# A change to a kernel

A Trainium2 kernel in raw Bass. Each change is traced through the code before it is run; then its result is given, and at the end why.

## The inputs

From the reference program:

~~~python
D_MODEL = 1024
BATCH = 1
SEQ = 2048
DEPTH = 1
MIX_WIDTH = D_MODEL
ATT_WIDTH = MIX_WIDTH // 2
CONV_WIDTH = MIX_WIDTH - ATT_WIDTH
ATT_HEADS = 4
ATT_DH = ATT_WIDTH // (2 * ATT_HEADS)
ATT_VH = 2 * ATT_DH
CONV_GROUPS = 8
CONV_K = 3
D_FF = ((8 * D_MODEL // 3 + 255) // 256) * 256
N_BUCKETS = 32
MAX_DISTANCE = 128
Q_BLOCK = 128
EPS = 1e-6
IN_WIDTH = 3 * ATT_WIDTH + 3 * CONV_WIDTH
kernel_name = 'hybrid_diffattn_shortconv_encoder'
_drawn_inputs = setup_inputs
def setup_inputs(seed: int = 0) -> dict:
    key = jax.random.key(seed)
    ks = jax.random.split(key, 20)
    f32 = jnp.float32
    nrm = lambda k, shape, scale: jax.random.normal(k, shape, f32) * scale
    return {
        'x': jax.random.normal(ks[0], (BATCH, SEQ, D_MODEL), f32),
        'norm_mix_g': 1.0 + nrm(ks[1], (DEPTH, D_MODEL), 0.02),
        'w_in': nrm(ks[2], (DEPTH, D_MODEL, IN_WIDTH), D_MODEL ** -0.5),
        'lambda_q1': nrm(ks[3], (DEPTH, ATT_DH), 0.1),
        'lambda_k1': nrm(ks[4], (DEPTH, ATT_DH), 0.1),
        'lambda_q2': nrm(ks[5], (DEPTH, ATT_DH), 0.1),
        'lambda_k2': nrm(ks[6], (DEPTH, ATT_DH), 0.1),
        'subln_g': 1.0 + nrm(ks[7], (DEPTH, ATT_VH), 0.02),
        'rel_bias': nrm(ks[8], (N_BUCKETS, ATT_HEADS), 0.5),
        'conv_w': nrm(ks[9], (DEPTH, CONV_K, CONV_WIDTH), CONV_K ** -0.5),
        'w_out': nrm(ks[10], (DEPTH, MIX_WIDTH, D_MODEL), MIX_WIDTH ** -0.5),
        'norm_ffn_g': 1.0 + nrm(ks[11], (DEPTH, D_MODEL), 0.02),
        'w_gate': nrm(ks[12], (DEPTH, D_MODEL, D_FF), D_MODEL ** -0.5),
        'w_up': nrm(ks[13], (DEPTH, D_MODEL, D_FF), D_MODEL ** -0.5),
        'w_down': nrm(ks[14], (DEPTH, D_FF, D_MODEL), D_FF ** -0.5),
        'final_g': 1.0 + nrm(ks[15], (D_MODEL,), 0.02),
    }
def setup_inputs(seed=0):
    import zlib
    import numpy as np
    out = dict(_drawn_inputs(seed))
    spreads = {}
    factors = {'lambda_q1': 4.691,
     'lambda_k1': 3.414,
     'lambda_q2': 8.0,
     'subln_g': 5.848,
     'norm_ffn_g': 4.87,
     'final_g': 2.859}
    for name, (base, spread) in spreads.items():
        noise = np.random.default_rng([zlib.crc32(name.encode()), seed]).standard_normal(out[name].shape)
        drawn = base * np.exp(spread * noise) if base else spread * noise
        out[name] = __import__('jax').numpy.asarray(drawn.astype(out[name].dtype))
    for name, factor in factors.items():
        out[name] = (out[name] * factor).astype(out[name].dtype)
    return out
~~~

## The kernel

This version passes the check below. Parts that the changes do not touch are left out, as marked.

~~~python
from contextlib import ExitStack
import concourse.bass as bass
from concourse import mybir
from concourse.alu_op_type import AluOpType as ALU
FP32 = mybir.dt.float32
F32R = mybir.dt.float32r
ACT = mybir.ActivationFunctionType
AXIS = mybir.AxisListType
P = 128
BANK = 512
SEQ, D = 2048, 1024
HEADS, DH = 4, 64
D_FF = 2816
EPS = 1e-6
LAM_INIT = 0.2
# ... lines 16 to 21 stand in the diff
F_CHUNKS = D_FF // P
TILES = SEQ // 2 // P
HALF = SEQ // 2
NEAR = 3 * P
LOWEST = -3.0e38
REACH = 256
def build(nc, x, norm_mix_g, w_in, lambda_q1, lambda_k1, lambda_q2, lambda_k2, subln_g, rel_bias, conv_w,
# ... lines 29 to 34 stand in the diff
    w_in_v = w_in[0].rearrange("(kt p) n -> p kt n", p=P)
    x_rows = x[0]
    with ExitStack() as kept:
        def sem(name):
            return kept.enter_context(nc.semaphore(name))
        def keep(name, shape, dt=FP32):
            return kept.enter_context(nc.sbuf_tensor(name, shape, dt))
        identity = keep("identity", [P, P])
        neg_half = keep("neg_half", [P, 4])
        bias_edges = keep("bias_edges", [P, HEADS, 2])
        neg_lambda = keep("neg_lambda", [P, 1])
# ... lines 46 to 71 stand in the diff
        rel_loaded, gain_loaded, const_loaded = map(sem, ("rel_loaded", "gain_loaded", "const_loaded"))
        identity_ready, rel_ready, bias_mm, bias_out, bias_stored = map(
            sem, ("identity_ready", "rel_ready", "bias_mm", "bias_out", "bias_stored"))
        lam_summed, lam_exped, lam_step = map(sem, ("lam_summed", "lam_exped", "lam_step"))
        w_loaded = [sem(f"w_loaded_{i}") for i in range(3)]
        x_loaded = [sem(f"x_loaded_{i}") for i in range(2)]
        w_hi_ready = sem("w_hi_ready")
        w_lo_ready = sem("w_lo_ready")
        sumsq_ready, mean_ready, rstd_ready = map(sem, ("sumsq_ready", "mean_ready", "rstd_ready"))
        u_ready = sem("u_ready")
        turned = sem("turned")
# ... lines 83 to 132 stand in the diff
        neg_max_ready, exp_ready, recip_ready, ratio_ready, scaled, mixed_ready = map(
            sem, ("neg_max_ready", "exp_ready", "recip_ready", "ratio_ready", "scaled", "mixed_ready"))
# ... lines 135 to 138 left out
        def exists(h, t, ahead=0):
            return not isinstance(h, int) or 0 <= 16 * h + t + ahead < 16 * HEADS
# ... lines 141 to 151 left out
        def turned_bank(h, t, index):
            return tile_turned[:, (groups_before(0, 16 * h + t if isinstance(h, int) else t) + index) % 2]
        def window_slice(t, half):
# ... lines 155 to 172 stand in the diff
        def back_buf(name, shape, dt=FP32, stack=back):
            return stack.enter_context(nc.sbuf_tensor(name, shape, dt))
        z_lo = ExitStack()
        z_t_lo = back_buf("z_t_lo", [P, KT, HALF], F32R, z_lo)
# ... lines 177 to 179 left out
        rows = back_buf("rows", [P, TILES, D])
# ... lines 181 to 224 left out
        block = kept.enter_context(nc.Block())
        @block.sync
        def _(sp):
            def load_weights(triple, r, column):
                sp.wait_ge(w_lo_ready, 3 * triple + r + 1)
                sp.dma_start(w_raw[:, r], w_in_v[:, :, bass.ds(column, P)]).then_inc(w_loaded[r], 16)
            def load_x(sb, j):
                sp.wait_ge(u_ready, 4 * sb + j + 1)
                rows = x_rows[sb * BANK + j * P:sb * BANK + (j + 1) * P, :] if isinstance(sb, int) else x_rows[bass.ds(sb * BANK + j * P, P), :]
# ... lines 234 to 244 left out
            for i, vec in enumerate((lambda_q1, lambda_k1, lambda_q2, lambda_k2)):
                sp.dma_start(lam_in[:, i], vec[0:1, :].to_broadcast([P, DH])).then_inc(const_loaded, 16)
            with nc.allow_non_contiguous_dma(reason="a few hundred elements, once"):
                sp.dma_start(subln_col[:, :], subln_g.rearrange("a p -> p a")).then_inc(const_loaded, 16)
                for g in range(CONV_GROUPS):
# ... lines 250 to 257 stand in the diff
                if not first:
                    store_first(sb - 1, 2)
# ... lines 260 to 264 left out
            store_first(SB - 2, 2)
            for r in range(3):
                load_weights(1, r, 3 * P + P * r)
# ... lines 268 to 284 stand in the diff
                    sp.dma_start(conv_dram[bass.ds(P * g, P), sb * BANK:(sb + 1) * BANK],
                                 conv_y[:, sb * BANK:(sb + 1) * BANK]).then_inc(conv_stored, 16)
            with sp.Fori(0, CONV_GROUPS - 1) as g:
                for r in range(3):
                    load_weights(g + QKV_TRIPLES + 1, r, P * g + CONV_FIRST[r] + P)
# ... lines 290 to 326 stand in the diff
                    load_v(head, tt)
                if t in (8, 9) and exists(h, 16):
                    sp.wait_ge(group_turned, groups_before(h, t - 2))
                    load_v(h + 1, t - 8)
                if t == 10 and exists(h, 16):
                    sp.wait_ge(window_ready, 3 * h + 2)
                    load_near(h + 1)
                if t % 4 == 3 and exists(h, t, -11):
                    sp.wait_ge(att_ready, 4 * h + t // 4 - 2 + 1)
# ... lines 336 to 345 stand in the diff
                for t in LATER:
                    attention_step(h, t)
            for t in LATER:
                attention_step(HEADS - 1, t)
            sp.wait_ge(att_stored, 16 + 16 * 16)
            def load_rows(half, i):
                sp.wait_ge(out_stored[i], 16 * half + 16)
                sp.dma_start(rows[:, i], x_rows[bass.ds(half * HALF + i * P, P), :]).then_inc(rows_loaded[i], 16)
# ... lines 354 to 394 left out
        def _(pool):
# ... lines 396 to 398 left out
            nc.gpsimd.affine_select(out=identity[:, :], in_=identity[:, :], compare_op=ALU.not_equal, fill=1.0,
                                    base=0, pattern=[[-1, P]], channel_multiplier=1).then_inc(identity_ready, 1)
# ... lines 401 to 424 left out
            with pool.Fori(0, 2) as half:
                for n in range(2):
                    for i in range(TILES):
                        pool.wait_ge(row_mean_ready, 2 * TILES * half + TILES * n + i + 1)
# ... lines 429 to 443 stand in the diff
                if isinstance(sb, int):
                    at = slice(sb * BANK + j * P, sb * BANK + (j + 1) * P)
                else:
                    nc.scalar.activation(carrier[:, j % 2:j % 2 + 1], identity[:, 0:1], ACT.Copy)
                    at = bass.ds(sb * BANK + j * P, P)
                nc.scalar.activation(u_t[0][:, :, at], u_turned[:, j % 2], ACT.Copy).then_inc(u_hi_ready, 1)
# ... lines 450 to 457 stand in the diff
                bias_vec = stage[:, h * BANK:(h + 1) * BANK]
                act.wait_ge(bias_mm, h + 1)
                nc.scalar.activation(bias_vec, projected[:, h * BANK:(h + 1) * BANK], ACT.Copy).then_inc(bias_out, 1)
                nc.scalar.activation(bias_edges[:, h], projected[:, h * BANK:(h + 1) * BANK:2 * REACH - 1],
                                     ACT.Copy).then_inc(bias_out, 1)
                act.wait_ge(bias_out, 2 * h + 1)
                act.dma_start(bias_dram[h], bias_vec).then_inc(bias_stored, 16)
# ... lines 465 to 487 left out
            with act.Fori(1, SB - 1) as sb:
                turn_next_block(sb, False)
            evacuate_first(SB - 2, 2)
# ... lines 491 to 505 stand in the diff
                    act.wait_ge(piece_ready, 12 * g + 12 * QKV_TRIPLES + 4 * r + 4)
                    split_weights(g + QKV_TRIPLES + 1, r)
            def fill_near(h):
                act.wait_ge(near_loaded, 16 * h + 16)
                nc.scalar.activation(window[:, HALF:HALF + NEAR], near_stage[:, :], ACT.Copy).then_inc(window_ready, 1)
            def fill_far(h, side):
# ... lines 512 to 528 stand in the diff
                nc.scalar.activation(rows, rows, ACT.Exp, bias=neg_max[:, t % 2, part:part + 1],
                                     accum_out=exp_sum[:, part, t % 16:t % 16 + 1]).then_inc(exp_ready, 1)
            def split_group(h, t, index):
                tile, q = step_groups(h, t)[index]
                act.wait_ge(group_turned, groups_before(h, t) + index + 1)
                if tile is None:
                    dst = v_part[0][:, 4 * q:4 * q + 4]
                else:
                    dst = a_t[0][:, 4 * q:4 * q + 4, tile % 4 * P:(tile % 4 + 1) * P]
                nc.scalar.activation(dst, turned_bank(h, t, index), ACT.Copy).then_inc(group_hi, 1)
            def attention_step(h, t):
# ... lines 540 to 547 left out
                for what in ACT_ORDER[t % 4].split():
# ... lines 549 to 552 left out
                    if what[0] == "g" and int(what[1]) < groups:
                        split_group(h, t, int(what[1]))
                    if what == "o" and exists(h, t, -8):
                        act.wait_ge(o_ready, 4 * h + t // 4 - 1)
                        if not exists(h, t):
# ... lines 558 to 580 stand in the diff
            fill_far(0, 0)
            for t in PROLOGUE:
                attention_step(0, t)
            with act.Fori(0, HEADS - 1) as h:
# ... lines 585 to 632 left out
            with act.Fori(0, 2) as half:
# ... lines 634 to 658 left out
                store_out(half, TILES - 3)
                store_out(half, TILES - 2)
# ... lines 661 to 666 stand in the diff
            dve.sem_inc(conv_evacuated, 4)
            dve.sem_inc(conv_stored, 16)
            dve.wait_ge(rel_loaded, 32)
            nc.vector.tensor_copy(rel_wide[:, :, :], rel_sb[:, :].rearrange("p (h o) -> p h o", o=1)
# ... lines 671 to 678 stand in the diff
                                        ALU.mult, ALU.add).then_inc(mean_ready, 1)
            def scale_x(sb, j):
                dve.wait_ge(rstd_ready, 4 * sb + j + 1)
                if not isinstance(sb, int) or j >= 2:
                    dve.wait_ge(turned, 4 * sb + j + 1)
                nc.vector.scalar_tensor_tensor(u_tile[:, j % 2], x_tile[:, j % 2], rstd[:, j:j + 1],
# ... lines 685 to 708 stand in the diff
            dve.wait_ge(const_loaded, 16 * N_CONST)
            nc.vector.tensor_scalar(subln_col[:, :], subln_col[:, :], 1.0 - LAM_INIT, None, ALU.mult)
            for i in range(2):
                nc.vector.tensor_tensor_reduce(out=lam_in[:, 2 * i], in0=lam_in[:, 2 * i], in1=lam_in[:, 2 * i + 1],
                                               op0=ALU.mult, op1=ALU.add, scale=1.0, scalar=0.0,
                                               accum_out=lam_sum[:, i:i + 1]).then_inc(lam_summed, 1)
            dve.wait_ge(lam_exped, 1)
# ... lines 716 to 727 stand in the diff
                    if r == 2:
                        dve.wait_ge(conv_evacuated, 4 + 12 * g + 8)
                        dve.wait_ge(conv_stored, 16 + 64 * g)
                        nc.vector.tensor_scalar(conv_y[:, :], stage[:, :], taps_of(g, 1), None, ALU.mult).then_inc(conv_step, 1)
                        dve.wait_ge(conv_step, 3 * g + 1)
                        nc.vector.scalar_tensor_tensor(conv_y[:, 1:SEQ], stage[:, 0:SEQ - 1], taps_of(g, 0),
                                                       conv_y[:, 1:SEQ], ALU.mult, ALU.add).then_inc(conv_step, 1)
# ... lines 735 to 738 left out
                    for sb in range(SB):
                        piece = slice(sb * BANK, (sb + 1) * BANK)
# ... lines 741 to 743 left out
                        elif r == 1:
                            dve.wait_ge(conv_evacuated, 4 + 12 * g + sb + 1)
                            nc.vector.tensor_tensor(stage[:, piece], projected[:, piece], stage[:, piece],
                                                    ALU.mult).then_inc(conv_evacuated, 1)
                        else:
                            nc.vector.tensor_tensor(conv_y[:, piece], projected[:, piece], conv_y[:, piece],
                                                    ALU.mult).then_inc(conv_evacuated, 1)
                    if not last:
                        split_weights(g + QKV_TRIPLES + 1, r)
            def taps_of(g, k):
# ... lines 754 to 783 stand in the diff
                                               in1=window[:, window_slice(t, half)], op0=ALU.add, op1=ALU.max,
                                               scale=1.0, scalar=LOWEST, accum_out=row_max[:, part, half:half + 1]).then_inc(bias_added, 1)
            def maximum(h, t, part):
                dve.wait_ge(bias_added, 2 + 64 * h + 4 * t + 2 * part + 2)
                nc.vector.reduce_max(neg_max[:, t % 2, part:part + 1], row_max[:, part], AXIS.X, negate=True).then_inc(neg_max_ready, 1)
            def split_group(h, t, index):
                tile, q = step_groups(h, t)[index]
                if tile is None:
                    at, parts = (slice(None), slice(4 * q, 4 * q + 4)), v_part
                else:
                    at, parts = (slice(None), slice(4 * q, 4 * q + 4), slice(tile % 4 * P, (tile % 4 + 1) * P)), a_t
                dve.wait_ge(group_hi, groups_before(h, t) + index + 1)
                nc.vector.tensor_tensor(parts[1][at], turned_bank(h, t, index), parts[0][at].bitcast(FP32), ALU.subtract).then_inc(group_lo, 1)
            def attention_step(h, t):
# ... lines 798 to 804 left out
                for what in DVE_ORDER[t % 4].split():
# ... lines 806 to 811 left out
                    if what == "r" and exists(h, t, -1):
                        tb, slot = (t - 1) % 16, (t - 1) % 2
# ... lines 814 to 816 left out
                        nc.vector.scalar_tensor_tensor(ratio[:, slot:slot + 1], exp_sum[:, 0, tb:tb + 1], neg_lambda[:, :],
                                                       recip_1[:, slot:slot + 1], ALU.mult, ALU.mult).then_inc(ratio_ready, 1)
                    if what == "h" and exists(h, t, -9):
                        back = (t // 4 - 2) % 4
                        dve.wait_ge(o_mean_ready, 4 * h + t // 4 - 1)
                        nc.vector.scalar_tensor_tensor(head_mean[:, :], sum_0_sq[:, 4 * back:4 * back + 4], EPS, o_norm[:, 0:4],
                                                       ALU.mult, ALU.add).then_inc(head_mean_ready, 1)
                    if what == "a" and exists(h, t, -11):
                        dve.wait_ge(spread_ready, 4 * h + t // 4 - 1)
# ... lines 826 to 843 stand in the diff
            with dve.Fori(0, HEADS - 1) as h:
                for t in LATER:
# ... lines 846 to 848 left out
            dve.sem_inc(m_lo_ready, 4)
            dve.sem_inc(y_added, 2)
# ... lines 851 to 866 left out
            def norm_rows(half, n, i):
                dve.wait_ge(row_rstd_ready, 2 * TILES * half + TILES * n + i + 1)
                gain, dst, done = ((ffn_gain, z_tile[:, i % 2], z_ready), (out_gain, rows[:, i], out_ready))[n]
                nc.vector.scalar_tensor_tensor(dst, rows[:, i], row_rstd[:, i:i + 1], gain[:, :],
                                               ALU.mult, ALU.mult).then_inc(done, 1)
            def split_z(half, i):
                dve.wait_ge(z_hi_ready, TILES * half + i + 1)
                at = slice(i * P, (i + 1) * P)
# ... lines 875 to 944 left out
        def _(pe):
# ... lines 946 to 1008 left out
            def turn_group(h, t, index):
# ... lines 1010 to 1015 left out
                for i in range(4):
                    if tile is None:
                        src = v_stage[:, q % 2, i * P:(i + 1) * P]
                    else:
                        src = exp_0[:, tile % 4, (4 * q + i) * P:(4 * q + i + 1) * P]
# ... lines 1021 to 1027 left out
                if e == 7:
                    last.then_inc(o_ready, 1)
            def units(h, t, ahead, n):
# ... lines 1031 to 1039 stand in the diff
                for what in PE_ORDER[t % 4].split():
                    n = int(what[1:] or 0)
                    if what[0] in "sS":
# ... lines 1043 to 1056 left out
                    if what == "R" and exists(h, t, -10):
                        pe.wait_ge(head_rstd_ready, 4 * h + t // 4 - 1)
                        for j in range(4):
                            last = nc.tensor.matmul(o_norm[:, j * P:(j + 1) * P], head_rstd[:, j:j + 1].to_broadcast([P, P]), identity[:, :],
                                                    start=True, stop=True)
# ... lines 1062 to 1071 stand in the diff
                for t in LATER:
                    attention_step(h, t)
            for t in LATER:
                attention_step(HEADS - 1, t)
            pe.sem_inc(y_ready, 2)
# ... lines 1077 to 1163 left out
~~~

## The check

Each version is built for the chip and then run in the instruction-level simulator with its race detector on. The run must end, and the outputs must be finite and agree with the reference within bounds. A version can fail by a data race, a semaphore race, a deadlock, NaN or inf, wrong values, a read of memory that it has not written, or a refusal by the build. The simulator fills memory that was never written with NaN and refuses most reads of bytes that still belong to an earlier tile. The race detector takes semaphore waits and drains, with what follows from them, as order. Queue order serves between TensorE's matmuls and transposes, except in the row-tile case below; on another engine it does not order a compute instruction's write after an earlier compute instruction's read, whatever the distance. It also counts as data races, when nothing orders them, two engines on one PSUM bank and 32-partition quadrant, reads included; two matmuls from different row tiles of one tiling mode into one bank and quadrant; and two Pool instructions in which different Q7 cores both read or both write the same 16 partitions, the cores being counted from each operand's start partition. A wait on an engine's compute instruction covers its earlier compute instructions. Most reads of SBUF or PSUM bytes last written under another tensor's name are refused, padding included.

## Change 1, to the kernel above

~~~diff
--- before.py
+++ after.py
@@ -16,6 +16,7 @@
 KT = D // P
 SB = SEQ // BANK
 QKV_TRIPLES = 4
+QK_TILES = 8
 CONV_GROUPS = SEQ // 4 // P
 CONV_FIRST = (2048, 2560, 1536)
 KEY_TILES = SEQ // P
@@ -29,6 +30,7 @@
           w_out, norm_ffn_g, w_gate, w_up, w_down, final_g, bucket_onehot, out):
     projected_dram = nc.dram_tensor("projected_t", (16, P, SEQ), FP32, kind="Internal").ap()
     qkv_dram = projected_dram[4:16]
+    qk_lo_dram = nc.dram_tensor("projected_qk_lo_t", (QK_TILES, P, SEQ), FP32, kind="Internal").ap()
     conv_dram = projected_dram[0:4].rearrange("g p s -> (g p) s")
     att_dram = nc.dram_tensor("att_t", (D // 2, SEQ), FP32, kind="Internal").ap()
     bias_dram = nc.dram_tensor("bias_vectors", (HEADS, P, 2 * REACH), FP32, kind="Internal").ap()
@@ -46,26 +48,28 @@
         subln_col = keep("subln_col", [P, 1])
         carrier = keep("carrier", [P, 4])
         front = ExitStack()
-        def buf(name, shape, dt=FP32):
-            return front.enter_context(nc.sbuf_tensor(name, shape, dt))
-        x_tile = buf("x_tile", [P, 2, D])
-        u_tile = buf("u_tile", [P, 2, D])
-        mix_gain = buf("mix_gain", [P, D])
-        u_t = [buf(f"u_t_{n}", [P, KT, SEQ], F32R) for n in ("hi", "lo")]
-        w_raw = buf("w_raw", [P, 3, KT, P])
-        w_part = [buf(f"w_part_{n}", [P, 3, KT, P], F32R) for n in ("hi", "lo")]
-        stage = buf("stage", [P, SEQ])
-        conv_y = buf("conv_y", [P, SEQ])
-        taps = buf("taps", [P, CONV_GROUPS, 3])
-        sumsq = buf("sumsq", [P, 4])
-        mean_eps = buf("mean_eps", [P, 4])
-        rstd = buf("rstd", [P, 4])
-        onehot = buf("onehot", [32, 2 * REACH])
-        rel_sb = buf("rel_sb", [32, HEADS])
-        rel_wide = buf("rel_wide", [32, HEADS, P])
-        lam_in = buf("lam_in", [P, 4, DH])
-        lam_sum = buf("lam_sum", [P, 2])
-        lam_exp = buf("lam_exp", [P, 2])
+        base = (nc.sbuf_base + 63) // 64 * 64
+        def placed(offset, name, shape, dt=FP32):
+            return nc.alloc_sbuf_tensor_at(name, shape, dt, offset=base + offset)
+        x_tile = placed(0, "x_tile", [P, 2, D])
+        u_tile = placed(8192, "u_tile", [P, 2, D])
+        mix_gain = placed(16384, "mix_gain", [P, D])
+        u_t = [placed(20480 + 65536 * n, f"u_t_{'hi' if n == 0 else 'lo'}", [P, KT, SEQ], F32R) for n in range(2)]
+        w_raw = placed(151552, "w_raw", [P, 3, KT, P])
+        w_part = [placed(163840 + 12288 * n, f"w_part_{'hi' if n == 0 else 'lo'}", [P, 3, KT, P], F32R) for n in range(2)]
+        stage = placed(188416, "stage", [P, SEQ])
+        conv_y = placed(196608, "conv_y", [P, SEQ])
+        onehot = placed(204800, "onehot", [32, 2 * REACH])
+        rel_wide = placed(206848, "rel_wide", [32, HEADS, P])
+        lam_in = placed(208896, "lam_in", [P, 4, DH])
+        taps = placed(209920, "taps", [P, CONV_GROUPS, 3])
+        sumsq = placed(209984, "sumsq", [P, 4])
+        mean_eps = placed(210016, "mean_eps", [P, 4])
+        rstd = placed(210048, "rstd", [P, 4])
+        rel_sb = placed(210080, "rel_sb", [32, HEADS])
+        lam_sum = placed(210112, "lam_sum", [P, 2])
+        lam_exp = placed(210144, "lam_exp", [P, 2])
+        first_lo = [stage[:, 3 * BANK:], conv_y[:, 2 * BANK:3 * BANK], conv_y[:, 3 * BANK:]]
         projected = front.enter_context(nc.psum_tensor("projected", [P, 4 * BANK], FP32))
         u_turned = front.enter_context(nc.psum_tensor("u_turned", [P, 2, KT, P], FP32))
         front.close()
@@ -83,50 +87,45 @@
         u_hi_ready = sem("u_hi_ready")
         u_lo_ready = sem("u_lo_ready")
         piece_ready = sem("piece_ready")
+        piece_hi_ready = sem("piece_hi_ready")
         piece_staged = sem("piece_staged")
         stored = [sem(f"stored_{i}") for i in range(4)]
+        lo_stored = [sem(f"lo_stored_{i}") for i in range(4)]
         conv_evacuated = sem("conv_evacuated")
         conv_step = sem("conv_step")
         conv_stored = sem("conv_stored")
         N_CONST = 4 + 1 + CONV_GROUPS
         mid = ExitStack()
-        def mid_buf(name, shape, dt=FP32):
-            return mid.enter_context(nc.sbuf_tensor(name, shape, dt))
-        exp_1 = mid_buf("exp_1", [P, 2, SEQ])
-        q_stage = mid_buf("q_stage", [P, 2, BANK])
-        a_t = [mid_buf(f"a_t_{n}", [P, KEY_TILES, BANK], F32R) for n in ("hi", "lo")]
-        k_sum = mid_buf("k_sum", [P, 2, 2, SEQ], F32R)
-        q_part = [mid_buf(f"q_part_{n}", [P, 2, 2, BANK], F32R) for n in ("hi", "lo")]
-        v_part = [mid_buf(f"v_part_{n}", [P, KEY_TILES, P], F32R) for n in ("hi", "lo")]
-        exp_0 = mid_buf("exp_0", [P, 4, SEQ])
-        window = mid_buf("window", [P, 2 * HALF + NEAR])
-        k_stage = mid_buf("k_stage", [P, 2, BANK])
-        v_stage = mid_buf("v_stage", [P, 2, BANK])
-        near_stage = mid_buf("near_stage", [P, NEAR])
-        o_t = mid_buf("o_t", [P, BANK])
-        o_sq = mid_buf("o_sq", [P, BANK])
-        att_out = mid_buf("att_out", [P, BANK])
-        mean_col = mid_buf("mean_col", [P, 1])
-        row_max = mid_buf("row_max", [P, 2, 2])
-        neg_max = mid_buf("neg_max", [P, 2, 2])
-        exp_sum = mid_buf("exp_sum", [P, 2, 16])
-        sum_0_sq = mid_buf("sum_0_sq", [P, 16])
-        recip_1 = mid_buf("recip_1", [P, 2])
-        ratio = mid_buf("ratio", [P, 2])
-        head_mean = mid_buf("head_mean", [P, 4])
-        head_rstd = mid_buf("head_rstd", [P, 4])
-        wait_pad = mid_buf("wait_pad", [P, 4])
+        k_sum = placed(0, "k_sum", [P, 2, 2, SEQ], F32R)
+        a_t = [placed(32768 + 32768 * n, f"a_t_{'hi' if n == 0 else 'lo'}", [P, KEY_TILES, BANK], F32R) for n in range(2)]
+        exp_0 = placed(98304, "exp_0", [P, 4, SEQ])
+        v_part = [placed(131072 + 8192 * n, f"v_part_{'hi' if n == 0 else 'lo'}", [P, KEY_TILES, P], F32R) for n in range(2)]
+        o_t = placed(147456, "o_t", [P, BANK])
+        o_sq = placed(149504, "o_sq", [P, BANK])
+        q_part = [placed(159744 - 8192 * n, f"q_part_{'hi' if n == 0 else 'lo'}", [P, 2, 2, BANK], F32R) for n in range(2)]
+        window = placed(167936, "window", [P, 2 * HALF + NEAR])
+        exp_1 = placed(177664, "exp_1", [P, 2, SEQ])
+        att_out = placed(194048, "att_out", [P, BANK])
+        v_stage = placed(202240, "v_stage", [P, 2, BANK])
+        near_stage = placed(206336, "near_stage", [P, NEAR])
+        mean_col = placed(210176, "mean_col", [P, 1])
+        row_max = placed(210208, "row_max", [P, 2, 2])
+        neg_max = placed(210240, "neg_max", [P, 2, 2])
+        exp_sum = placed(210272, "exp_sum", [P, 2, 16])
+        sum_0_sq = placed(210400, "sum_0_sq", [P, 16])
+        recip_1 = placed(210464, "recip_1", [P, 2])
+        ratio = placed(210496, "ratio", [P, 2])
+        head_mean = placed(210528, "head_mean", [P, 4])
+        head_rstd = placed(210560, "head_rstd", [P, 4])
+        wait_pad = placed(210592, "wait_pad", [P, 4])
         scores = mid.enter_context(nc.psum_tensor("scores", [P, 2, HALF], FP32))
         tile_turned = mid.enter_context(nc.psum_tensor("tile_turned", [P, 2, 4, P], FP32))
         o_sum = mid.enter_context(nc.psum_tensor("o_sum", [P, BANK], FP32))
         o_norm = mid.enter_context(nc.psum_tensor("o_norm", [P, BANK], FP32))
         mid.close()
-        q_loaded, k_loaded, near_loaded, att_stored = map(sem, ("q_loaded", "k_loaded", "near_loaded", "att_stored"))
-        first_k_loaded = sem("first_k_loaded")
+        k_loaded, near_loaded, att_stored = map(sem, ("k_loaded", "near_loaded", "att_stored"))
+        q_loaded = [sem(f"q_loaded_{i}") for i in range(2)]
         v_loaded = [sem(f"v_loaded_{i}") for i in range(2)]
-        q_hi_ready, k_hi_ready = sem("q_hi_ready"), sem("k_hi_ready")
-        q_ready = sem("q_ready")
-        k_ready = sem("k_ready")
         window_ready = sem("window_ready")
         scores_ready = sem("scores_ready")
         bias_added = sem("bias_added")
@@ -155,18 +154,20 @@
             start = HALF * half + 15 * P - P * (t % 16) - (14 * P - HALF)
             start = min(max(start, 0), HALF + NEAR)
             return slice(start, start + HALF)
+        def weight_scale(triple, r):
+            return DH ** -0.5 if isinstance(triple, int) and 3 * triple + r < HEADS else 1.0
         PROLOGUE, LATER = range(0, 8), range(8, 24)
-        K_LOAD_STEPS, K_SPLIT_STEPS = (8, 9, 11, 12), (9, 11, 12, 14)
+        K_LOAD_STEPS = (8, 9, 11, 12)
         PE_ORDER = ("s1 g0 g1 s2 s3 g2 g3 M",
                     "s0 s1 g0 g1 s2 g2 e0 s3 e1 g3 e2",
                     "s0 e3 g0 s1 g1 e4 s2 s3 e5 g2 R",
                     "s0 e6 g0 s1 g1 s2 g2 e7 s3 g3 g4 S0")
         ACT_ORDER = ("x1 g0 o g1 x0 g2 g3",
-                     "x1 g0 q g1 g2 x0 g3",
+                     "x1 g0 g1 g2 x0 g3",
                      "x1 g0 g1 x0 g2",
                      "x1 g0 g1 g2 x0 g3 g4")
         DVE_ORDER = ("b0 r b1 m0 g0 g1 b2 b3 g2 m1 g3",
-                     "b0 r g0 h b1 g1 m0 b2 g2 b3 q m1 g3",
+                     "b0 r g0 h b1 g1 m0 b2 g2 b3 m1 g3",
                      "b0 r b1 m0 g0 b2 g1 b3 m1 g2",
                      "a b0 r g0 b1 m0 g1 g2 b2 b3 m1 g3 g4")
         back = ExitStack()
@@ -250,8 +251,9 @@
                     sp.dma_start(taps[:, g], conv_w[0, :, g * P:(g + 1) * P].rearrange("k p -> p k")).then_inc(const_loaded, 16)
             def store_first(sb, r):
                 sp.wait_ge(piece_staged, 3 + 3 * sb + r + 1)
-                dst = qkv_dram[r, :, sb * BANK:(sb + 1) * BANK] if isinstance(sb, int) else qkv_dram[r, :, bass.ds(sb * BANK, BANK)]
-                sp.dma_start(dst, stage[:, r * BANK:(r + 1) * BANK]).then_inc(stored[r], 16)
+                rows = slice(sb * BANK, (sb + 1) * BANK) if isinstance(sb, int) else bass.ds(sb * BANK, BANK)
+                sp.dma_start(qkv_dram[r, :, rows], stage[:, r * BANK:(r + 1) * BANK]).then_inc(stored[r], 16)
+                sp.dma_start(qk_lo_dram[r, :, rows], first_lo[r]).then_inc(lo_stored[r], 16)
             def next_block(sb, first):
                 for j in range(4):
                     load_x(sb + 1, j)
@@ -268,17 +270,17 @@
             for r in range(3):
                 store_first(SB - 1, r)
             def store_qkv(t, r):
+                tile = 3 * t + r
                 for sb in range(SB):
+                    piece = slice(sb * BANK, (sb + 1) * BANK)
                     sp.wait_ge(piece_staged, 3 + 12 * t + 4 * r + sb + 1)
-                    sp.dma_start(qkv_dram[bass.ds(3 * t + r, 1), :, sb * BANK:(sb + 1) * BANK],
-                                 stage[:, sb * BANK:(sb + 1) * BANK]).then_inc(stored[sb], 16)
-            with sp.Fori(1, QKV_TRIPLES - 1) as t:
+                    sp.dma_start(qkv_dram[tile, :, piece], stage[:, piece]).then_inc(stored[sb], 16)
+                    if tile < QK_TILES:
+                        sp.dma_start(qk_lo_dram[tile, :, piece], conv_y[:, piece]).then_inc(lo_stored[sb], 16)
+            for t in range(1, QKV_TRIPLES):
                 for r in range(3):
-                    load_weights(t + 1, r, 3 * P * t + 3 * P + P * r)
+                    load_weights(t + 1, r, 3 * P * t + 3 * P + P * r if t + 1 < QKV_TRIPLES else CONV_FIRST[r])
                     store_qkv(t, r)
-            for r in range(3):
-                load_weights(QKV_TRIPLES, r, CONV_FIRST[r])
-                store_qkv(QKV_TRIPLES - 1, r)
             def store_conv(g):
                 for sb in range(SB):
                     sp.wait_ge(conv_evacuated, 4 + 12 * g + 8 + sb + 1)
@@ -290,37 +292,43 @@
                 store_conv(g)
             for sb in range(SB):
                 sp.wait_ge(stored[sb], 16 + 16 * ((4 if sb < 3 else 0) + 9))
-            for half in range(2):
-                sp.dma_start(q_stage[half * DH:(half + 1) * DH], qkv_dram[0, :, 0:BANK].rearrange("(c r) s -> r c s", c=2)
-                             ).then_inc(q_loaded, 16)
-                sp.dma_start(exp_1[half * DH:(half + 1) * DH], qkv_dram[HEADS].rearrange("(c r) s -> r c s", c=2)
-                             ).then_inc(first_k_loaded, 16)
-            store_conv(CONV_GROUPS - 1)
-            sp.wait_ge(conv_stored, 16 + 64 * CONV_GROUPS)
-            sp.wait_ge(bias_stored, 16 * HEADS)
-            sp.wait_ge(piece_ready, 12 * QKV_TRIPLES + 12 * CONV_GROUPS)
-            sp.wait_ge(u_lo_ready, 2 + 4 * SB)
-            def load_q(h, b):
-                sp.wait_ge(q_ready, 4 * h + b + 1)
-                for half in range(2):
-                    src = qkv_dram[bass.ds(h + b // 4, 1), :, (b % 4) * BANK:(b % 4 + 1) * BANK]
-                    sp.dma_start(q_stage[half * DH:(half + 1) * DH], src.rearrange("o (c r) s -> r (o c) s", c=2)).then_inc(q_loaded, 16)
+                sp.wait_ge(lo_stored[sb], 16 + 16 * ((4 if sb < 3 else 0) + 5))
+            def load_q(block):
+                h, b = block
+                for n, src in enumerate((qkv_dram, qk_lo_dram)):
+                    piece = src[bass.ds(h + b // 4, 1), :, (b % 4) * BANK:(b % 4 + 1) * BANK].rearrange("o (c r) s -> r (o c) s", c=2)
+                    for half in range(2):
+                        sp.dma_start(q_part[n][half * DH:(half + 1) * DH, b % 2].bitcast(FP32), piece).then_inc(q_loaded[b % 2], 16)
             def load_k(h, j):
-                sp.wait_ge(k_ready, 4 * h + j + 1)
-                for half in range(2):
-                    src = qkv_dram[bass.ds(h + HEADS, 1), :, j * BANK:(j + 1) * BANK]
-                    sp.dma_start(k_stage[half * DH:(half + 1) * DH], src.rearrange("o (c r) s -> r (o c) s", c=2)).then_inc(k_loaded, 16)
+                for n, src in enumerate((qkv_dram[HEADS:2 * HEADS], qk_lo_dram[HEADS:2 * HEADS])):
+                    piece = src[bass.ds(h, 1), :, j * BANK:(j + 1) * BANK].rearrange("o (c r) s -> r (o c) s", c=2)
+                    slot = k_sum[n * DH:(n + 1) * DH, bass.ds(h % 2, 1), :, j * BANK:(j + 1) * BANK]
+                    sp.dma_start(slot.rearrange("p o c s -> p (o c) s").bitcast(FP32), piece).then_inc(k_loaded, 16)
             def load_v(h, j):
                 sp.dma_start(v_stage[:, j % 2], qkv_dram[bass.ds(h + 2 * HEADS, 1), :, j * BANK:(j + 1) * BANK]).then_inc(v_loaded[j % 2], 16)
             def load_near(h):
                 row = bias_dram[bass.ds(h, 1), 0, 0:1]
                 sp.dma_start(near_stage[:, :], bass.AP(row.tensor, row.offset + P, [[2 * REACH - 1, P], [1, NEAR]])).then_inc(near_loaded, 16)
+            sp.wait_ge(u_lo_ready, 2 + 4 * SB)
+            sp.wait_ge(turned, 2 + 4 * SB)
+            for j in range(4):
+                load_k(0, j)
+            sp.wait_ge(w_lo_ready, 3 + 24)
+            load_q((0, 0))
+            store_conv(CONV_GROUPS - 1)
+            sp.wait_ge(bias_stored, 16 * HEADS)
+            load_near(0)
+            sp.wait_ge(piece_ready, 12 * QKV_TRIPLES + 12 * CONV_GROUPS)
+            load_q((0, 1))
+            sp.wait_ge(conv_stored, 16 + 64 * CONV_GROUPS)
+            load_v(0, 0)
+            load_v(0, 1)
             def attention_step(h, t):
                 tt = t % 16
                 head = h + t // 16
-                if t % 4 == 3 and exists(h, t, 5):
-                    load_q(h, t // 4 + 2)
                 if t in K_LOAD_STEPS and exists(h, 16):
+                    if t == K_LOAD_STEPS[0]:
+                        sp.wait_ge(scores_ready, 64 * h + 4 * t)
                     load_k(h + 1, K_LOAD_STEPS.index(t))
                 if tt in (2, 3) and exists(h, t):
                     sp.wait_ge(group_turned, groups_before(h, t + 1))
@@ -336,10 +344,9 @@
                     back = t // 4 - 2
                     sp.dma_start(att_dram[bass.ds(P * h + P * (back // 4), P), (back % 4) * BANK:(back % 4 + 1) * BANK],
                                  att_out[:, :]).then_inc(att_stored, 16)
-            load_near(0)
-            load_v(0, 0)
-            load_v(0, 1)
-            load_q(0, 1)
+                if t % 4 == 3 and exists(h, t, 5):
+                    sp.wait_ge(scores_ready, 64 * h + 4 * t + 4)
+                    load_q((h, t // 4 + 2))
             for t in PROLOGUE:
                 attention_step(0, t)
             with sp.Fori(0, HEADS - 1) as h:
@@ -429,15 +436,16 @@
                         nc.gpsimd.tensor_tensor(row_rstd[:, i:i + 1], row_mean[:, i:i + 1], neg_half[:, 0:1], ALU.pow).then_inc(row_rstd_ready, 1)
         @block.scalar
         def _(act):
-            act.sem_inc(piece_staged, 3)
             for i in range(4):
                 act.sem_inc(stored[i], 16)
             def split_weights(triple, r):
                 act.wait_ge(w_loaded[r], 16 * triple + 16)
-                nc.scalar.activation(w_part[0][:, r], w_raw[:, r], ACT.Copy).then_inc(w_hi_ready, 1)
+                nc.scalar.activation(w_part[0][:, r], w_raw[:, r], ACT.Copy, scale=weight_scale(triple, r)).then_inc(w_hi_ready, 1)
             def square(sb, j):
                 act.wait_ge(x_loaded[j % 2], 32 * sb + 16 * (j // 2) + 16)
-                nc.scalar.activation(conv_y[:, (j % 2) * D:(j % 2 + 1) * D], x_tile[:, j % 2], ACT.Square,
+                if not isinstance(sb, int) or sb or j:
+                    act.wait_ge(sumsq_ready, 4 * sb + j)
+                nc.scalar.activation(conv_y[:, 0:D], x_tile[:, j % 2], ACT.Square,
                                      accum_out=sumsq[:, j:j + 1]).then_inc(sumsq_ready, 1)
             def split_u(sb, j):
                 act.wait_ge(turned, 2 + 4 * sb + j + 1)
@@ -450,8 +458,8 @@
             def evacuate_first(sb, r):
                 act.wait_ge(piece_ready, 3 * sb + r + 1)
                 act.wait_ge(stored[r], 16 * sb + 16)
-                nc.scalar.activation(stage[:, r * BANK:(r + 1) * BANK], projected[:, r * BANK:(r + 1) * BANK],
-                                     ACT.Copy).then_inc(piece_staged, 1)
+                nc.scalar.activation(stage[:, r * BANK:(r + 1) * BANK].bitcast(F32R), projected[:, r * BANK:(r + 1) * BANK],
+                                     ACT.Copy).then_inc(piece_hi_ready, 1)
             square(0, 0)
             square(0, 1)
             for h in range(HEADS):
@@ -491,15 +499,20 @@
             for r in range(3):
                 evacuate_first(SB - 1, r)
                 split_weights(1, r)
-            def evacuate(t, r):
+            def split_piece(t, r):
                 for sb in range(SB):
                     act.wait_ge(piece_ready, 12 * t + 4 * r + sb + 1)
                     act.wait_ge(stored[sb], 16 + 16 * ((4 if sb < 3 else 0) - 3) + 48 * t + 16 * r)
-                    nc.scalar.activation(stage[:, sb * BANK:(sb + 1) * BANK], projected[:, sb * BANK:(sb + 1) * BANK],
-                                         ACT.Copy).then_inc(piece_staged, 1)
-            with act.Fori(1, QKV_TRIPLES) as t:
+                    if (t, r, sb) == (1, 0, 3):
+                        act.wait_ge(lo_stored[0], 16 + 64)
+                    nc.scalar.activation(stage[:, sb * BANK:(sb + 1) * BANK].bitcast(F32R), projected[:, sb * BANK:(sb + 1) * BANK],
+                                         ACT.Copy).then_inc(piece_hi_ready, 1)
+            for t in range(1, QKV_TRIPLES):
                 for r in range(3):
-                    evacuate(t, r)
+                    if 3 * t + r < QK_TILES:
+                        split_piece(t, r)
+                    else:
+                        act.wait_ge(piece_ready, 12 * t + 4 * r + 4)
                     split_weights(t + 1, r)
             with act.Fori(0, CONV_GROUPS - 1) as g:
                 for r in range(3):
@@ -512,17 +525,6 @@
                 at = HALF + NEAR if side else 0
                 nc.scalar.activation(window[:, at:at + HALF], bias_edges[:, bass.ds(h, 1), side].to_broadcast([P, HALF]),
                                      ACT.Copy).then_inc(window_ready, 1)
-            def split_q(h, b):
-                act.wait_ge(q_loaded, 128 * h + 32 * b + 32)
-                nc.scalar.activation(q_part[0][:, b % 2], q_stage[:, :, :], ACT.Copy, scale=DH ** -0.5).then_inc(q_hi_ready, 1)
-            def split_first_k(j):
-                nc.scalar.activation(k_sum[:, 0, :, j * BANK:(j + 1) * BANK], exp_1[:, :, j * BANK:(j + 1) * BANK],
-                                     ACT.Copy).then_inc(k_hi_ready, 1)
-            def split_k(h, j):
-                act.wait_ge(k_loaded, 128 * (h - 1) + 32 * j + 32)
-                nc.scalar.activation(carrier[:, 3:4], identity[:, 0:1], ACT.Copy)
-                nc.scalar.activation(k_sum[:, bass.ds(h % 2, 1), :, j * BANK:(j + 1) * BANK], k_stage[:, :, :],
-                                     ACT.Copy).then_inc(k_hi_ready, 1)
             def exponential(h, t, part):
                 rows = exp_0[:, t % 4] if part == 0 else exp_1[:, t % 2]
                 act.wait_ge(neg_max_ready, 32 * h + 2 * t + part + 1)
@@ -558,23 +560,13 @@
                             act.wait_ge(att_ready, 4 * h + t // 4 - 2)
                         nc.scalar.activation(o_t[:, :], o_sum[:, :], ACT.Copy)
                         nc.scalar.activation(o_sq[:, :], o_sum[:, :], ACT.Square).then_inc(o_sq_ready, 1)
-                    if what == "q" and exists(h, t, 3):
-                        split_q(h, t // 4 + 1)
                 for index in range(ACT_ORDER[t % 4].count("g"), groups):
                     split_group(h, t, index)
-                if t in K_SPLIT_STEPS and exists(h, 16):
-                    split_k(h + 1, K_SPLIT_STEPS.index(t))
                 if t == 15 and exists(h, 16):
                     act.wait_ge(bias_added, 2 + 64 * h + 4 * 14)
                     nc.scalar.activation(carrier[:, 1:2], identity[:, 0:1], ACT.Copy)
                     fill_far(h + 1, 1)
             act.wait_ge(piece_ready, 12 * QKV_TRIPLES + 12 * CONV_GROUPS)
-            split_q(0, 0)
-            act.wait_ge(first_k_loaded, 32)
-            for j in range(4):
-                split_first_k(j)
-            act.wait_ge(conv_stored, 16 + 64 * CONV_GROUPS)
-            act.wait_ge(conv_evacuated, 4 + 12 * CONV_GROUPS)
             act.wait_ge(w_lo_ready, 3 + 24)
             fill_far(0, 1)
             fill_near(0)
@@ -661,6 +653,9 @@
                 store_out(half, TILES - 1)
         @block.vector
         def _(dve):
+            dve.sem_inc(piece_staged, 3)
+            for i in range(4):
+                dve.sem_inc(lo_stored[i], 16)
             dve.sem_inc(w_lo_ready, 3)
             dve.sem_inc(u_ready, 2)
             dve.sem_inc(u_lo_ready, 2)
@@ -671,8 +666,8 @@
                                   .to_broadcast([32, HEADS, P])).then_inc(rel_ready, 1)
             def split_weights(triple, r):
                 dve.wait_ge(w_hi_ready, 3 * triple + r + 1)
-                nc.vector.tensor_tensor(w_part[1][:, r], w_raw[:, r], w_part[0][:, r].bitcast(FP32),
-                                        ALU.subtract).then_inc(w_lo_ready, 1)
+                nc.vector.scalar_tensor_tensor(w_part[1][:, r], w_raw[:, r], weight_scale(triple, r), w_part[0][:, r].bitcast(FP32),
+                                               ALU.mult, ALU.subtract).then_inc(w_lo_ready, 1)
             def mean(sb, j):
                 dve.wait_ge(sumsq_ready, 4 * sb + j + 1)
                 nc.vector.tensor_scalar(mean_eps[:, j:j + 1], sumsq[:, j:j + 1], 1.0 / D, EPS,
@@ -685,24 +680,38 @@
                                                mix_gain[:, :], ALU.mult, ALU.mult).then_inc(u_ready, 1)
             def split_u(sb, j):
                 dve.wait_ge(u_hi_ready, 4 * sb + j + 1)
-                at = slice(j * P, (j + 1) * P) if isinstance(sb, int) else bass.ds(sb * BANK + j * P, P)
+                at = slice(sb * BANK + j * P, sb * BANK + (j + 1) * P) if isinstance(sb, int) else bass.ds(sb * BANK + j * P, P)
                 nc.vector.tensor_tensor(u_t[1][:, :, at], u_turned[:, j % 2], u_t[0][:, :, at].bitcast(FP32),
                                         ALU.subtract).then_inc(u_lo_ready, 1)
-            def norm_block(sb, between):
+            def split_first(sb, r):
+                dve.wait_ge(piece_hi_ready, 3 * sb + r + 1)
+                dve.wait_ge(lo_stored[r], 16 * sb + 16)
+                nc.vector.tensor_tensor(first_lo[r].bitcast(F32R), projected[:, r * BANK:(r + 1) * BANK], stage[:, r * BANK:(r + 1) * BANK],
+                                        ALU.subtract).then_inc(piece_staged, 1)
+            def norm_block(sb, between=None, pieces=()):
                 mean(sb, 0)
                 mean(sb, 1)
                 scale_x(sb, 0)
                 scale_x(sb, 1)
                 mean(sb, 2)
+                if 2 in pieces:
+                    split_first(sb - 2, 2)
+                if 0 in pieces:
+                    split_first(sb - 1, 0)
                 split_u(sb, 0)
-                between(0)
+                if between:
+                    between(0)
                 scale_x(sb, 2)
                 mean(sb, 3)
                 split_u(sb, 1)
-                between(1)
+                if between:
+                    between(1)
                 scale_x(sb, 3)
+                if 1 in pieces:
+                    split_first(sb - 1, 1)
                 split_u(sb, 2)
-                between(2)
+                if between:
+                    between(2)
                 split_u(sb, 3)
             dve.wait_ge(gain_loaded, 16)
             norm_block(0, lambda r: split_weights(0, r))
@@ -716,12 +725,33 @@
             nc.vector.tensor_tensor(lam_sum[:, 0:1], lam_exp[:, 1:2], lam_exp[:, 0:1], ALU.subtract).then_inc(lam_step, 1)
             dve.wait_ge(lam_step, 1)
             nc.vector.tensor_scalar(neg_lambda[:, :], lam_sum[:, 0:1], -LAM_INIT, None, ALU.add).then_inc(lam_step, 1)
-            with dve.Fori(1, SB) as sb:
-                norm_block(sb, lambda r: None)
+            norm_block(1, pieces=(0, 1))
+            with dve.Fori(2, SB) as sb:
+                norm_block(sb, pieces=(0, 1, 2))
+            split_first(SB - 2, 2)
             for r in range(3):
+                split_first(SB - 1, r)
                 split_weights(1, r)
-            with dve.Fori(1, QKV_TRIPLES) as t:
+            def split_piece(t, r):
+                tile = 3 * t + r
+                for sb in range(SB):
+                    piece = slice(sb * BANK, (sb + 1) * BANK)
+                    if tile < QK_TILES:
+                        dve.wait_ge(piece_hi_ready, 12 * t + 4 * r + sb + 1)
+                        if (t, r) == (1, 0):
+                            for n in range(3):
+                                dve.wait_ge(lo_stored[n], 16 + 64)
+                        else:
+                            dve.wait_ge(lo_stored[sb], 16 + 16 * ((4 if sb < 3 else 0) - 3) + 48 * t + 16 * r)
+                        nc.vector.tensor_tensor(conv_y[:, piece].bitcast(F32R), projected[:, piece], stage[:, piece],
+                                                ALU.subtract).then_inc(piece_staged, 1)
+                    else:
+                        dve.wait_ge(piece_ready, 12 * t + 4 * r + sb + 1)
+                        dve.wait_ge(stored[sb], 16 + 16 * ((4 if sb < 3 else 0) - 3) + 48 * t + 16 * r)
+                        nc.vector.tensor_copy(stage[:, piece], projected[:, piece]).then_inc(piece_staged, 1)
+            for t in range(1, QKV_TRIPLES):
                 for r in range(3):
+                    split_piece(t, r)
                     split_weights(t + 1, r)
             def conv_group(g, last):
                 for r in range(3):
@@ -754,30 +784,18 @@
                 return taps[:, bass.ds(g, 1), k] if not isinstance(g, int) else taps[:, g, k:k + 1]
             for sb in range(SB):
                 dve.wait_ge(stored[sb], 16 + 16 * ((4 if sb < 3 else 0) + 9))
+                dve.wait_ge(lo_stored[sb], 16 + 16 * ((4 if sb < 3 else 0) + 5))
             with dve.Fori(0, CONV_GROUPS - 1) as g:
                 conv_group(g, False)
             conv_group(CONV_GROUPS - 1, True)
-            dve.sem_inc(q_ready, 1)
-            dve.sem_inc(k_ready, 1)
             dve.sem_inc(bias_added, 2)
             dve.sem_inc(group_lo, 2)
             dve.sem_inc(att_stored, 16)
-            def split_q(h, b):
-                dve.wait_ge(q_hi_ready, 4 * h + b + 1)
-                nc.vector.scalar_tensor_tensor(q_part[1][:, b % 2], q_stage[:, :, :], DH ** -0.5,
-                                               q_part[0][:, b % 2].bitcast(FP32), ALU.mult, ALU.subtract).then_inc(q_ready, 1)
-            def split_first_k(j):
-                upper = k_sum[DH:P, 0, :, j * BANK:(j + 1) * BANK]
-                dve.wait_ge(k_hi_ready, j + 1)
-                nc.vector.tensor_tensor(upper, exp_1[DH:P, :, j * BANK:(j + 1) * BANK], upper.bitcast(FP32),
-                                        ALU.subtract).then_inc(k_ready, 1)
-            def split_k(h, j):
-                upper = k_sum[DH:P, bass.ds(h % 2, 1), :, j * BANK:(j + 1) * BANK]
-                dve.wait_ge(k_hi_ready, 4 * h + j + 1)
-                nc.vector.tensor_tensor(upper, k_stage[DH:P, :, :], upper.bitcast(FP32), ALU.subtract).then_inc(k_ready, 1)
             def add_bias(h, t, unit):
                 part, half = divmod(unit, 2)
                 rows = exp_0[:, t % 4] if part == 0 else exp_1[:, t % 2]
+                if (t, unit) == (0, 2):
+                    dve.wait_ge(conv_stored, 16 + 64 * CONV_GROUPS)
                 dve.wait_ge(scores_ready, 64 * h + 4 * t + unit + 1)
                 nc.vector.memset(wait_pad[:, unit:unit + 1], 0.0)
                 nc.vector.tensor_tensor_reduce(out=rows[:, half * HALF:(half + 1) * HALF], in0=scores[:, unit % 2],
@@ -826,18 +844,10 @@
                         dve.wait_ge(att_stored, 64 * h + 16 * (t // 4 - 2) + 16)
                         nc.vector.scalar_tensor_tensor(att_out[:, :], o_t[:, :], subln_col[:, :], o_norm[:, :],
                                                        ALU.mult, ALU.mult).then_inc(att_ready, 1)
-                    if what == "q" and exists(h, t, 3):
-                        split_q(h, t // 4 + 1)
                 for index in range(DVE_ORDER[t % 4].count("g"), groups):
                     split_group(h, t, index)
-                if t in K_SPLIT_STEPS and exists(h, 16):
-                    split_k(h + 1, K_SPLIT_STEPS.index(t))
             dve.wait_ge(piece_ready, 12 * QKV_TRIPLES + 12 * CONV_GROUPS)
-            split_q(0, 0)
-            for j in range(4):
-                split_first_k(j)
             dve.wait_ge(conv_evacuated, 4 + 12 * CONV_GROUPS)
-            dve.wait_ge(conv_stored, 16 + 64 * CONV_GROUPS)
             nc.vector.memset(mean_col[:, :], 1.0 / P)
             for t in PROLOGUE:
                 attention_step(0, t)
@@ -1031,9 +1041,9 @@
                 tile = t + ahead
                 if exists(h, tile):
                     if n == 0 and tile % 4 == 0:
-                        pe.wait_ge(q_ready, 1 + 4 * h + tile // 4 + 1)
+                        pe.wait_ge(q_loaded[tile // 4 % 2], 64 * (2 * h + tile // 8 + 1))
                     if n == 0 and tile % 16 == 0:
-                        pe.wait_ge(k_ready, 1 + 4 * (h + tile // 16) + 4)
+                        pe.wait_ge(k_loaded, 128 * (h + tile // 16 + 1))
                     score_unit(h, tile, n)
             def attention_step(h, t):
                 groups = len(step_groups(h, t))
@@ -1062,10 +1072,11 @@
                         last.then_inc(spread_ready, 1)
                 for index in range(PE_ORDER[t % 4].count("g"), groups):
                     turn_group(h, t, index)
-            pe.wait_ge(w_lo_ready, 3 + 24)
+            pe.wait_ge(conv_evacuated, 4 + 12 * CONV_GROUPS - 2)
             for what in PE_ORDER[3].split():
                 if what[0] == "S":
                     units(0, 0, 0, int(what[1:]))
+            pe.wait_ge(conv_evacuated, 4 + 12 * CONV_GROUPS)
             for t in PROLOGUE:
                 attention_step(0, t)
             with pe.Fori(0, HEADS - 1) as h:
~~~

### Trace

1. Hunks in order.
- QK_TILES = 8 and a new DRAM tensor `qk_lo_dram`.
- `front` SBUF buffers get fixed offsets. `first_lo` names stage bank 3 and conv_y banks 2 and 3.
- New `piece_hi_ready` and `lo_stored[4]`. `mid` buffers get fixed offsets, q_stage and k_stage go, and so do the q/k ready semaphores.
- `weight_scale` added; "q" leaves ACT_ORDER and DVE_ORDER.
- SP stores hi and lo, unrolls the triples, and loads q and k straight into `q_part` and `k_sum`.
- ACT rounds pieces to F32R in stage and scales w hi; `square` writes conv_y[:, 0:D].
- DVE presets piece_staged and lo_stored, subtracts lo, copies V, and drops split_q and split_k.
- PE waits q_loaded, k_loaded and conv_evacuated.

2. Space. The last mid byte is 210592 + 16 = 210608. The kept tensors are about 512 + 16 + 32 + 4 + 4 + 16 = 584 bytes, or about 672 if each is padded to 32, so base is at most about 704. The end is about 211312, against about 212,800. It fits by about 1,500 bytes.

3. Front layout: x_tile 0–8192, u_tile to 16384, mix_gain to 20480, u_t to 151552, w_raw to 163840, w_part to 188416, stage to 196608, conv_y to 204800, onehot to 206848, rel_wide to 208896. lam_in ends at 209920, and taps needs 48 of 64 bytes. Mid: k_sum 0–32768, a_t to 98304, exp_0 to 131072, v_part to 147456, o_t and o_sq to 151552, q_part to 167936, window to 177664 (9728 bytes), exp_1 to 194048, att_out to 196096, v_stage 202240–206336, near_stage to 207872. Nothing overlaps within one phase; exp_sum (128 bytes) and sum_0_sq (64) fit exactly.

4. First pieces: is piece_staged in count order? norm_block(1) issues (0,0),(0,1); sb=2 issues (0,2),(1,0),(1,1); sb=3 issues (1,2),(2,0),(2,1); then (2,2),(3,0..2). So real count 3sb+r+1 on top of preset 3 matches `3 + 3 * sb + r + 1`. One engine makes all increments. `lo_stored[r] >= 16 * sb + 16` means sb earlier stores plus the preset.

5. Does `square` tread on first_lo? D = 1024 columns is conv_y banks 0 and 1; first_lo uses 2 and 3. Its rewrite of the same columns waits `sumsq_ready, 4 * sb + j`, so the earlier write is complete. Stage bank 3 also held bias_vec for h=3, read by ACT's DMA. split_first(0,0) is behind ACT's evacuate_first(0,0), which itself overwrites bias bank 0. The bias_stored wait that frees those banks lies in left-out lines.

6. norm_block(1) now has an int sb, so `if not isinstance(sb, int) or j >= 2` skips the turned wait for j=0,1. Does scale_x(1,0) overwrite u_tile[:,0] while PE turns (0,2)? DVE has earlier run split_u(0,3), which waits u_hi_ready 4; ACT's split_u(0,3) waited `turned, 2 + 4 * sb + j + 1` = 6, the preset 2 plus four turns. The read is already behind DVE. The changed `at` in split_u supplies sb*BANK for the int 1.

7. Could the inserted split_first stall the ring? SP's load_x(sb+1,3) needs real u_ready 4(sb+1)+2, which is scale_x(sb+1,1), issued before any split_first of that block. store_first(sb-1,2) follows the loads, and its split comes next. On PE, piece (sb,0) must precede the turn of (sb+1,2), because DVE scales row tile 2 after split_first(sb,0). PE's order there is left out, and so is ACT's; nothing printed shows a cycle.

8. Triples. (1,0): stored waits are 80 for sb<3 and 16 for sb=3. ACT adds lo_stored[0] ≥ 80 before stage bank 3, DVE all three ≥ 80 before conv_y. (1,1): lo_stored 96 and 32, one store more. Tile 7 is (2,1), the last hi/lo tile, with piece_hi_ready up to 24+4+4 = 32. Tile 8 is (2,2): stored 32+96+32 = 160 = 16 + 16·(4+5), so DVE may write stage. Ends: lo_stored 16+16·9 = 160 and 96 for bank 3; SP and DVE both wait these. For V tiles, ACT's `piece_ready, 12 * t + 4 * r + 4` guards w_part.

9. Two engines on a projected bank: DVE reads bank sb only after ACT's piece_hi_ready for it, and piece_staged then covers both readers for PE. The subtract has one PSUM input and one SBUF input, which is legal: the Trainium skill's PSUM page permits a VectorE instruction one PSUM tensor.

10. Values. weight_scale gives 0.125 for tiles 0 to 3, that is triple 0 and (1,0), on both halves of the split. A power of two scales exactly, and conv triples with a register index get 1.0. k_sum rows 0–63 take hi and 64–127 lo, as the removed code made them; both halves of each q_part are filled with the same rows.

11. Early k: k_sum slot 0 is bytes 0–16384, x_tile and u_tile only. `u_lo_ready, 2 + 4 * SB` and `turned, 2 + 4 * SB` are the full totals, and x_tile's readers lie behind them. DRAM sources are behind full stored and lo_stored.

12. load_q((0,0)) writes 151552–155648 and 159744–163840, w_raw r=0 and r=2: w_lo_ready 27 covers all 24 splits. load_q((0,1)) takes w_raw r=1 and w_part hi r=0, behind piece_ready 96. near_stage lies on onehot and rel_wide, read by PE before bias_mm, hence behind bias_stored. v_stage reaches into conv_y and onehot, behind conv_stored 272.

13. PE's start: `conv_evacuated, 4 + 12 * CONV_GROUPS - 2` = 50 leaves only sb 2 and 3 of the last r=2, banks 2 and 3. S0 is unit 0, scores[:, 0], banks 0 and 1. Full 52 is waited before the rest.

14. DMA counts. load_q adds 64 per block to its slot's semaphore; the wait 64·(2h + tile//8 + 1) gives 64, 64, 128, 128, then 192 at tile 16. load_k adds 128 per head. Reuse: load_q at t=3 waits scores_ready 16, block 0 fully scored. load_k(h+1) waits 64h+32, so head h-1 is scored, and for h=0 u_t and mix_gain are dead too. att_ready now precedes load_q in SP; at t=11 it needs spread from step 10, while the block loaded is wanted at the end of step 15. No cycle.

15. Removed waits. ACT lost conv_stored and conv_evacuated: window lies in w_part, behind piece_ready and w_lo_ready. DVE's exp_1 overlaps stage, whose last reads are its own, behind conv_evacuated 52; its conv_stored wait stays at (0,2).

16. Back buffers over the moved mid ones: SP's rows follow att_stored 272; the other engines' early accesses are left out and cannot be judged.

17. Weighing: no printed line shows a fault. The riskiest new access is the early k_sum load over x_tile and u_tile, closed by `sp.wait_ge(turned, 2 + 4 * SB)`. What remains is the unseen PE order in the first blocks (a hang) and unseen prefetches (a race). The forecast is a pass.

Verdict before the run: it passes the check (chance of passing: 75 in 100).

### Result

The version passed the check. It also gave the right result on a Trainium2 chip.

## Why change 1 passed

A near version failed with a data race:

~~~text
PsumBankConflict: PSUM bank conflict (core 0): PE WRITE(scores) and the earlier DVE READ(projected) both use PSUM bank 0, partitions 0-31, and nothing orders them: the earlier instruction is DVE instruction #185 and engine PE is only synchronized with DVE instructions through #184.
Prior Instruction I-3174 : DVE TensorTensor wait:S[piece_ready]>=93 out=[dt.float32@conv_y_58_set:[[2048, 128], [1, 512]]] in=[dt.float32@projected_set:[[2048, 128], [1, 512]], dt.float32@conv_y_58_set:[[2048, 128], [1, 512]]] op=AluOpType.mult  update:S[conv_evacuated]++1
[cut]
~~~

From that version to this one:

~~~diff
--- before.py
+++ after.py
@@ -1073,8 +1073,9 @@
                 for index in range(PE_ORDER[t % 4].count("g"), groups):
                     turn_group(h, t, index)
-            pe.wait_ge(w_lo_ready, 3 + 24)
+            pe.wait_ge(conv_evacuated, 4 + 12 * CONV_GROUPS - 2)
             for what in PE_ORDER[3].split():
                 if what[0] == "S":
                     units(0, 0, 0, int(what[1:]))
+            pe.wait_ge(conv_evacuated, 4 + 12 * CONV_GROUPS)
             for t in PROLOGUE:
                 attention_step(0, t)
~~~

The risk sits where PE writes the first `scores` half into banks that `projected` still fills. `projected` and `scores` are each first in their PSUM group, and `front.close()` frees the banks; the message puts both in bank 0. `scores[:, 0]` is 1024 fp32, banks 0 and 1.

In the near version PE waited `w_lo_ready, 3 + 24`, then `q_loaded` and `k_loaded` inside `units`. That count is full once the triple-7 weights are split, in conv group 2, before the last group begins. The DVE read in the message waits `piece_ready` 93 = 48 + 36 + 8 + 1: last group, r=2, sb 0, bank 0. PE was ordered only through DVE #184, one instruction short of #185.

The old kernel stood behind `q_ready`: `split_q(0, 0)` came after `conv_group(CONV_GROUPS - 1, True)` on DVE, and a wait on an engine's compute instruction covers its earlier compute instructions. Direct DMA into `q_part` replaced it with `q_loaded`, issued before the last `store_conv`.

`4 + 12 * CONV_GROUPS - 2` is 50, met when sb 0 and 1 are evacuated, so unit 0 is clear. The second wait, 52, frees banks 2 and 3 for the prologue.

The rule, that two engines on one bank and quadrant need an order, comes from the check and message; the Trainium skill's PSUM page says the chip raises an error. The near version on a chip: not run.

The trace in hindsight. The forecast was right. Step 13 decided it: 50 leaves only sb 2 and 3, and S0 writes banks 0 and 1, which is the line the near run lacked. It did not name `q_ready` as the protection removed, and step 17 ranked the early `k_sum` load as riskier.



Step 5 (the bias wait), step 7 (PE and ACT order in the first blocks) and step 16 (back buffers) rested on left-out lines. The simulator pass settles these for the checker: no hang in the first blocks, no race from the prefetches. The chip run shows only that the result was right.

To carry over. When a DMA load replaces an engine's producing instruction, list what the old semaphore also ordered: here `q_ready` held PE behind DVE's last `projected` reads in the reused PSUM banks, and a wait on that evacuation count had to take its place.
